# A change to a kernel

A Trainium2 kernel in raw Bass. Each change is traced through the code before it is run; then its result is given, and at the end why.

## The inputs

From the reference program:

~~~python
D_MODEL = 1024
BATCH = 1
SEQ = 2048
DEPTH = 2
N_META = 16
BLOCK = 128
ROPE_THETA = 10000.0
NORM_EPS = 1e-6
NEG_INF = -1e30
A_HEADS = 16
A_KV_HEADS = 2
A_HEAD_DIM = D_MODEL // A_HEADS
A_GROUP = A_HEADS // A_KV_HEADS
A_WINDOW = 128
A_Q_W = A_HEADS * A_HEAD_DIM
A_KV_W = A_KV_HEADS * A_HEAD_DIM
A_QKV = A_Q_W + 2 * A_KV_W
B_HEADS = 16
B_NOPE = 64
B_ROPE = 32
B_V = 64
B_Q_RANK = D_MODEL // 4
B_KV_RANK = D_MODEL // 8
B_IN = B_Q_RANK + B_KV_RANK + B_ROPE
N_GROUPS = 4
EXPERTS_PER_GROUP = 8
N_EXPERTS = N_GROUPS * EXPERTS_PER_GROUP
TOP_K = 2
D_EXPERT = D_MODEL // 4
MOE_BLOCK = 128
N_A_LAYERS = (DEPTH + 1) // 2
N_B_LAYERS = DEPTH // 2
kernel_name = "hybrid_swa_sink_mla_hier_moe_meta"
_drawn_inputs = setup_inputs
def setup_inputs(seed: int = 0) -> dict:
    key = jax.random.key(seed)
    ks = iter(jax.random.split(key, 32))
    f32 = jnp.float32
    def nrm(shape):
        return jax.random.normal(next(ks), shape, f32)
    def dense(shape, fan_in):
        return nrm(shape) * (fan_in ** -0.5)
    def gain(shape):
        return 1.0 + 0.02 * nrm(shape)
    return {
        "x": nrm((BATCH, SEQ, D_MODEL)),
        "meta_tokens": nrm((N_META, D_MODEL)),
        "attn_norm": gain((DEPTH, D_MODEL)),
        "ffn_norm": gain((DEPTH, D_MODEL)),
        "final_norm": gain((D_MODEL,)),
        "a_w_qkv": dense((N_A_LAYERS, D_MODEL, A_QKV), D_MODEL),
        "a_b_qkv": 0.02 * nrm((N_A_LAYERS, A_QKV)),
        "a_sinks": 0.5 * nrm((N_A_LAYERS, A_HEADS)),
        "a_w_o": dense((N_A_LAYERS, A_Q_W, D_MODEL), A_Q_W),
        "a_b_o": 0.02 * nrm((N_A_LAYERS, D_MODEL)),
        "b_w_in": dense((N_B_LAYERS, D_MODEL, B_IN), D_MODEL),
        "b_q_norm": gain((N_B_LAYERS, B_Q_RANK)),
        "b_kv_norm": gain((N_B_LAYERS, B_KV_RANK)),
        "b_w_uq": dense((N_B_LAYERS, B_Q_RANK, B_HEADS * (B_NOPE + B_ROPE)), B_Q_RANK),
        "b_w_ukv": dense((N_B_LAYERS, B_KV_RANK, B_HEADS * (B_NOPE + B_V)), B_KV_RANK),
        "b_w_o": dense((N_B_LAYERS, B_HEADS * B_V, D_MODEL), B_HEADS * B_V),
        "moe_w_group": dense((DEPTH, D_MODEL, N_GROUPS), D_MODEL),
        "moe_b_group": 0.01 * nrm((DEPTH, N_GROUPS)),
        "moe_w_router": dense((DEPTH, D_MODEL, N_EXPERTS), D_MODEL),
        "moe_b_router": 0.01 * nrm((DEPTH, N_EXPERTS)),
        "moe_w_gate": dense((DEPTH, N_EXPERTS, D_MODEL, D_EXPERT), D_MODEL),
        "moe_w_up": dense((DEPTH, N_EXPERTS, D_MODEL, D_EXPERT), D_MODEL),
        "moe_w_down": dense((DEPTH, N_EXPERTS, D_EXPERT, D_MODEL), D_EXPERT),
    }
def setup_inputs(seed=0):
    import zlib
    import numpy as np
    out = dict(_drawn_inputs(seed))
    spreads = {}
    factors = {'final_norm': 2.877,
     'a_sinks': 6.854,
     'b_q_norm': 5.696,
     'b_kv_norm': 6.176,
     'moe_b_group': 3.599}
    for name, (base, spread) in spreads.items():
        noise = np.random.default_rng([zlib.crc32(name.encode()), seed]).standard_normal(out[name].shape)
        drawn = base * np.exp(spread * noise) if base else spread * noise
        out[name] = __import__('jax').numpy.asarray(drawn.astype(out[name].dtype))
    for name, factor in factors.items():
        out[name] = (out[name] * factor).astype(out[name].dtype)
    return out
~~~

## The kernel

This version passes the check below. Parts that the changes do not touch are left out, as marked.

~~~python
import math
from contextlib import ExitStack
import concourse.bass as bass
import numpy as np
from concourse import mybir
F32 = mybir.dt.float32
F32R = mybir.dt.float32r
BF16 = mybir.dt.bfloat16
I32 = mybir.dt.int32
U32 = mybir.dt.uint32
ALU = mybir.AluOpType
ACT = mybir.ActivationFunctionType
AX = mybir.AxisListType
P = 128
D = 1024
DC = D // P
SEQ = 2048
META = 16
NT = 1 + SEQ // P
# ... lines 20 to 22 left out
HEADS, HD = 16, 64
QW, KVW = HEADS * HD, 2 * HD
# ... lines 25 to 43 left out
class At:
    def __init__(self, turn, c, unroll=2):
        self.turn, self.c, self.unroll = turn, c, unroll
# ... lines 47 to 59 left out
    def uses(self):
# ... lines 61 to 69 left out
def over_steps(eng, first, last, loop_from, loop_to, body, unroll=2):
# ... lines 71 to 98 left out
def tile_at(i):
    return slice(i.c, i.c + 1) if i.turn is None else bass.ds(i.n, 1)
def bcast(vec, n):
    return vec.rearrange("(a n) -> a n", a=1).to_broadcast([P, n])
def attention_a(nc, io, dram):
    with ExitStack() as ctx:
# ... lines 105 to 108 left out
        GW = [512, 512, QKV - 1024]
# ... lines 110 to 146 left out
        PRJ = s.ps("PRJ", [P, 512])
        S = s.ps("S", [P, 2, 2, 512])
# ... lines 149 to 188 left out
        with nc.Block() as block:
            @block.sync
            def _(sp):
                sp.dma_start(ident[:, :], io["ident"]).then_inc(early, 16)
                sp.dma_start(gcol[:, :], io["gain_a"]).then_inc(early, 16)
                def load_x(n):
# ... lines 195 to 197 left out
                    if n == 0:
                        sp.wait_ge(zeroed, 1)
                        sp.dma_start(x[0:META, 0, :], io["meta_tokens"]).then_inc(x_in[0], 16)
# ... lines 201 to 222 left out
                for k in range(4):
                    for g in range(2):
                        at = META * (2 * k + g)
                        sp.dma_start(vmeta[at:at + META, k, HD * g:HD * g + HD], v[0:META, 0, HD * g:HD * g + HD]).then_inc(vm_ready, 16)
# ... lines 227 to 233 left out
                for b in range(2):
                    sp.wait_ge(o_out[b], 16 * ((NT + 1 - b) // 2))
            @block.gpsimd
            def _(pool):
# ... lines 238 to 264 left out
                def scale(H):
# ... lines 266 to 272 left out
                    nc.gpsimd.tensor_tensor(pmeta[:, H % 2, :].rearrange("p (h k) -> p h k", k=META), heads[:, :, 0:META],
                                            by.unsqueeze(2).to_broadcast([P, 8, META]), ALU.mult).then_inc(scaled, 1)
# ... lines 275 to 299 left out
            def _(act):
# ... lines 301 to 318 left out
                def raise_k(n):
# ... lines 320 to 327 left out
                    nc.scalar.copy(k_hi[:, n % 4, META + P:BAND], PRJ[:, 0:P]).then_inc(qk_high, 1)
# ... lines 329 to 377 left out
            def _(dve):
# ... lines 379 to 382 left out
                def add(n, g):
# ... lines 384 to 387 left out
                    to, r = slice(512 * g, 512 * g + min(GW[g], QW + KVW - 512 * g)), rstd[:, n % 2:n % 2 + 1]
                    last = nc.vector.scalar_tensor_tensor(out=qk[:, n % 2, to], in0=PRJ[:, 0:to.stop - to.start], scalar=r,
                                                          in1=bqkv[:, to], op0=ALU.mult, op1=ALU.add)
# ... lines 391 to 398 left out
                def lower_k(n):
                    dve.wait_ge(qk_high, 3 * n + 3)
                    last = k_hi[:, n % 4, META + P:BAND].bitcast(F32)
                    if n == 0:
                        for r in range(4):
                            nc.vector.tensor_tensor(k_lo[:, r, 0:META], PRJ[:, 0:META], last[:, 0:META], ALU.subtract)
                    nc.vector.tensor_tensor(k_lo[:, (n + 1) % 4, META:META + P], PRJ[:, 0:P], last, ALU.subtract)
                    nc.vector.tensor_tensor(k_lo[:, n % 4, META + P:BAND], PRJ[:, 0:P], last, ALU.subtract).then_inc(qk_low, 1)
# ... lines 407 to 447 left out
                for q in range(NP + 8):
# ... lines 449 to 451 left out
                    if q < NP:
# ... lines 453 to 456 left out
                        for g in range(2):
                            j = 2 * i + g
                            last = nc.vector.tensor_tensor_reduce(out=z[:, q % 2, g, :], in0=S[:, q % 2, g, 0:BAND], in1=mask[:, min(n, 2), :],
# ... lines 460 to 482 left out
            def _(pe):
# ... lines 484 to 496 left out
                def project(n, g):
                    if g == 0:
                        pe.wait_ge(x_split, 2 * n + 2)
                    elif n >= 1:
# ... lines 501 to 503 left out
                    to, w = PRJ[:, 0:GW[g]], slice(512 * g, 512 * g + GW[g])
                    for c in range(DC):
                        if n == 0 and g == 0:
                            pe.wait_ge(w_split, c + 1)
                        nc.tensor.matmul(to, x_hi[:, c, :], w_hi[:, c, w], start=(c == 0), stop=False)
                        nc.tensor.matmul(to, x_hi[:, c, :], w_lo[:, c, w], start=False, stop=False)
                        last = nc.tensor.matmul(to, x_lo[:, c, :], w_hi[:, c, w], start=False, stop=(c == DC - 1))
# ... lines 511 to 536 left out
                for q in range(NP + 7):
                    n, k = divmod(q, PAIRS)
                    if q < NP:
# ... lines 540 to 545 left out
                        for c, (qs, ks) in enumerate(((q_hi, k_hi), (q_hi, k_lo), (q_lo, k_hi))):
                            for g in range(2):
                                last = nc.tensor.matmul(S[:, q % 2, g, 0:BAND], qs[HD * g:HD * g + HD, n % 2, k, :], ks[HD * g:HD * g + HD, n % 4, :],
# ... lines 549 to 552 left out
                    if 0 <= u < NP:
# ... lines 554 to 559 left out
                        for a in range(4):
                            g, b = divmod(a, 2)
                            last = nc.tensor.transpose(PT[:, i % 2, P * a:P * a + P], prob[:, H % 3, i, g, META + P * b:META + P * b + P], ident[:, :])
# ... lines 563 to 592 left out
def project_and_route(nc, io, dram, keep, layer):
    with ExitStack() as ctx:
# ... lines 595 to 597 left out
        skip = 0 if first else 1
        T = NT - skip
        loop_to = T - 1 - (T - 1 - 4) % 2
        def part(t):
            return t[P * skip:t.shape[0], :]
# ... lines 603 to 617 left out
        info = s.sb("info", [P, NT, 7])
# ... lines 619 to 687 left out
        with nc.Block() as block:
            @block.sync
            def _(sp):
                def weights(c):
                    if c >= 4:
                        sp.wait_ge(w_split, c - 3)
                    if first:
                        for g in range(2):
                            at = QW // 2 * g + HD * c
                            sp.dma_start(wo[HD * g:HD * g + HD, c % 4, :], io["a_w_o"][0, at:at + HD, :]).then_inc(w_in[c % 4], 16)
# ... lines 698 to 713 left out
                def load(i):
# ... lines 715 to 722 left out
                    elif i.turn is None and i.c == 0:
                        sp.dma_start(res[0:META, 0, :], io["meta_tokens"]).then_inc(res_in[0], 16)
# ... lines 725 to 729 left out
                def step(i):
                    if i.turn is None and i.c == 0:
# ... lines 732 to 742 left out
                    if i.turn is None and i.c == 0:
# ... lines 744 to 754 left out
            def _(pool):
# ... lines 756 to 764 left out
                def bias(i):
                    pool.wait_ge(res_in[i.slot], (i.uses + 1) * 16)
                    nc.gpsimd.tensor_tensor(res[:, i.slot, :], res[:, i.slot, :], bo[:, :], ALU.add).then_inc(biased, 1)
                def step(i):
                    if i.turn is None and i.c == 0 and first:
# ... lines 770 to 779 left out
                    if j.turn is None and j.c == -1:
# ... lines 781 to 784 left out
                    if j.live(T):
                        pool.wait_ge(placed, j.count(1, 1))
                        pool.sem_inc(held, 1)
                        for k in range(2):
                            pool.indirect_dma_start(dram["slot"], bass.IndirectOffsetOnAxis(ap=desti[:, j.slot, k:k + 1], axis=0),
# ... lines 790 to 794 left out
            def _(act):
                def split(i):
                    for b in range(2):
                        if b == 0:
                            act.wait_ge(o_in[i.slot], (i.uses + 1) * 16)
# ... lines 800 to 811 left out
                def step(i):
                    k = i.back(2)
                    if i.turn is None and i.c >= T and i.back(1).live(T):
# ... lines 815 to 834 left out
            def _(dve):
# ... lines 836 to 847 left out
                def route(j):
                    if j.turn is None and j.c == 0:
# ... lines 850 to 882 left out
                    about = info[:, skip:NT, :][:, tile_at(j), :].rearrange("p a k -> p (a k)")
# ... lines 884 to 894 left out
                    nc.vector.tensor_scalar(keep["weights"][:, skip:NT, :][:, tile_at(j), :].rearrange("p a k -> p (a k)"), eexp[:, :], esum[:, :], None, ALU.mult)
                    dve.drain().then_inc(weighed, 1)
                def place_tile(j):
                    dve.wait_ge(ranked, j.count(1, 1))
                    if j.after(2):
                        dve.wait_ge(scattered[j.slot], j.uses * 32)
                    about = info[:, skip:NT, :][:, tile_at(j), :].rearrange("p a k -> p (a k)")
# ... lines 902 to 912 left out
                def step(i):
                    j = i.back(1)
                    if j.live(T):
                        dve.wait_ge(rstd_ready, j.count(1, 1))
                        if j.after(2):
                            dve.wait_ge(xn_out[j.slot], j.uses * 16)
# ... lines 919 to 924 left out
                    if i.live(T):
                        for b in range(2):
                            dve.wait_ge(projected, i.count(2, 1 + b))
                            if b == 0:
                                if first:
                                    dve.wait_ge(biased, i.count(1, 1))
                                else:
                                    dve.wait_ge(res_in[i.slot], (i.uses + 1) * 16)
                                if i.after(2):
                                    dve.wait_ge(h_out[i.slot], i.uses * 16)
# ... lines 935 to 948 left out
            def _(pe):
# ... lines 950 to 956 left out
                def products(i, b, c):
                    w = slice(512 * b, 512 * b + 512)
# ... lines 959 to 969 left out
                def logit(j):
                    if j.turn is None and j.c == 0:
# ... lines 972 to 978 left out
                def step(i):
# ... lines 980 to 993 left out
                    if i.turn is None and i.c >= T and j.live(T):
# ... lines 995 to 1004 left out
def experts(nc, io, dram, keep, layer):
    with ExitStack() as ctx:
# ... lines 1007 to 1015 left out
        blocks = s.sb("blocks", [1, EXPERTS])
# ... lines 1017 to 1024 left out
        slot = s.sb("slot", [P, 4, 2, 2], I32)
# ... lines 1026 to 1036 left out
        G = s.ps("G", [P, 2, 512])
        U = s.ps("U", [P, 2, 512])
        Y = s.ps("Y", [P, 2, 512])
# ... lines 1040 to 1061 left out
        def pick(t, e):
            return t[e.c] if e.turn is None else t[bass.ds(e.n, 1)].rearrange("a p n -> (a p) n")
        def pick3(t, e):
            return t[e.c] if e.turn is None else t[bass.ds(e.n, 1)].rearrange("a p c n -> (a p) c n")
        with nc.Block() as block:
            @block.sync
            def _(sp):
# ... lines 1069 to 1074 left out
                def step(e):
                    if e.c == 0 and e.turn is None:
# ... lines 1077 to 1090 left out
                    if layer == 1 and (e.c in (2, 3, 4, 5) if e.turn is None else e.c == 6):
                        t = (e.c + 4) if e.turn is None else e.turn
                        at = slice(t, t + 1) if e.turn is None else bass.ds(t, 1)
                        sp.dma_start(keep["h"][:, at, :].rearrange("p a d -> p (a d)"),
                                     dram["h"][P:ROWS, :].rearrange("(t p) d -> t p d", p=P)[at, :, :].rearrange("a p d -> (a p) d")
# ... lines 1096 to 1104 left out
            def _(pool):
                def gather(e):
# ... lines 1107 to 1110 left out
                    pool.indirect_dma_start(x[:, e.slot4, :], None, dram["xn"],
                                            bass.IndirectOffsetOnAxis(ap=grow[:, e.slot4, 0:1], axis=0)).then_inc(x_in[e.slot4], 16)
                    pool.indirect_dma_start(xr[:, e.slot4, :], None, xn_parts,
                                            bass.IndirectOffsetOnAxis(ap=grow[:, e.slot4, 1:2], axis=0)).then_inc(xr_in[e.slot4], 16)
                def step(e):
# ... lines 1116 to 1121 left out
                    if f.live(EXPERTS):
# ... lines 1123 to 1126 left out
                        pool.indirect_dma_start(dram["y"], bass.IndirectOffsetOnAxis(ap=prow[:, f.slot4, 0:1], axis=0),
                                                y[:, f.slot, :], None, bounds_check=2 * ROWS - 1, oob_is_err=False).then_inc(y_out[f.slot], 16)
                        pool.indirect_dma_start(y_parts, bass.IndirectOffsetOnAxis(ap=prow[:, f.slot4, 1:2], axis=0),
# ... lines 1130 to 1134 left out
            def _(act):
                def step(e):
# ... lines 1137 to 1153 left out
                    if g.live(EXPERTS):
                        if g.after(2):
                            act.wait_ge(y_out[g.slot], g.uses * 32)
# ... lines 1157 to 1162 left out
            def _(dve):
# ... lines 1164 to 1174 left out
                def find_places(e):
                    if e.after(4):
                        dve.wait_ge(y_out[e.slot], (e.uses - 1) * 32)
# ... lines 1178 to 1180 left out
                def along(t, of, width):
                    return t.unsqueeze(2).to_broadcast([1, of, width])
                def across(t, of, width):
                    return t.unsqueeze(1).to_broadcast([1, of, width])
                def list_beyond(k):
# ... lines 1186 to 1191 left out
                    if k == 2:
                        nc.vector.reduce_sum(blocks[:, :], grid[:, :, 0:OVER], AX.X)
                    if k == 3:
                        nc.vector.tensor_tensor(grid[:, :, :], along(index[:, :], EXPERTS, EXPERTS), across(index[:, :], EXPERTS, EXPERTS), ALU.is_ge)
                    if k == 4:
                        nc.vector.tensor_tensor(grid[:, :, :], grid[:, :, :], across(blocks[:, :], EXPERTS, EXPERTS), ALU.mult)
# ... lines 1198 to 1204 left out
                    if k == 8:
                        nc.vector.tensor_tensor(grid[:, :, :], grid[:, :, :], across(blocks[:, :], BEYOND, EXPERTS), ALU.mult)
# ... lines 1207 to 1217 left out
                def step(e):
                    if e.c == 0 and e.turn is None:
# ... lines 1220 to 1234 left out
                    if e.turn is None and 1 <= e.c <= 10:
# ... lines 1236 to 1246 left out
                    if g.live(EXPERTS):
                        if g.after(2):
                            dve.wait_ge(y_out[g.slot], g.uses * 32)
# ... lines 1250 to 1253 left out
            def _(pe):
                pe.wait_ge(consts, 32)
                def step(e):
# ... lines 1257 to 1285 left out
                    if g.live(EXPERTS):
                        pe.wait_ge(d_split, g.count(1, 1))
                        pe.wait_ge(h_ready, g.count(1, 1))
                        for b in range(2):
                            if g.after(1):
                                pe.wait_ge(y_act if b else y_dve, g.count(2 if b else 1, 0))
                            for k in range(FC):
                                hi, lo = h_hi[:, g.slot, k, :], h_lo[:, g.slot, k, :]
                                w = slice(512 * b, 512 * b + 512)
                                to = Y[:, (b + g.c) % 2, :]
                                nc.tensor.matmul(to, hi, wd_hi[:, k, w], start=(k == 0), stop=False)
                                nc.tensor.matmul(to, hi, wd_lo[:, k, w], start=False, stop=False)
                                last = nc.tensor.matmul(to, lo, wd_hi[:, k, w], start=False, stop=(k == FC - 1))
# ... lines 1299 to 1306 left out
def combine_and_project_b(nc, io, dram, keep):
    with ExitStack() as ctx:
# ... lines 1309 to 1372 left out
        h_out, k_out, v_out, q_out = (s.sems(n, 2) for n in ("h_out", "k_out", "v_out", "q_out"))
        def columns(i):
            if i.turn is None:
                return slice(0, META) if i.c == 0 else slice(META + (i.c - 1) * P, META + i.c * P)
            return bass.ds(i.n * P - (P - META), P)
        with nc.Block() as block:
            @block.sync
            def _(sp):
                def load(i):
                    if i.after(2):
                        sp.wait_ge(xn_ready, i.back(2).count(1, 1))
                        sp.wait_ge(h_out[i.slot], i.uses * 16)
# ... lines 1385 to 1402 left out
                def step(i):
# ... lines 1404 to 1407 left out
                    if j.live():
                        sp.wait_ge(k_act, j.count(1, 1))
                        sp.wait_ge(k_dve, j.count(1, 1))
                        n = META if (j.turn is None and j.c == 0) else P
                        for a in range(2):
                            sp.dma_start(dram["kT"].rearrange("(c a) d t -> a d c t", a=2)[a][:, :, columns(j)],
                                         kT[HD * a:HD * a + HD, j.slot, :, 0:n]).then_inc(k_out[j.slot], 16)
                        sp.wait_ge(cT_ready, j.count(1, 1))
# ... lines 1416 to 1423 stand in the diff
                        sp.wait_ge(qT_dve, k.count(2, 2))
                        sp.sem_inc(passed, 1)
                        sp.dma_start(dram["qT"].rearrange("h d (t q) -> t d h q", q=P)[tile_at(k)].rearrange("a d h q -> (a d) h q"),
                                     qT[:, k.slot, :, :]).then_inc(q_out[k.slot], 16)
                    if i.back(-2).live() and i.after(0):
                        load(i.back(-2))
                over_steps(sp, 0, 3 + NT, 4, NT - 5, step, unroll=4)
                for b in range(2):
# ... lines 1432 to 1438 stand in the diff
                nc.gpsimd.memset(half[:, :], -0.5)
                pool.drain()
                def rope(x, rot, out, i, n):
# ... lines 1442 to 1480 left out
                over_steps(pool, -1, 2 + NT, 4, NT - 1, step, unroll=4)
            @block.scalar
            def _(act):
# ... lines 1484 to 1493 left out
                def step(i):
# ... lines 1495 to 1498 left out
                    if i.live():
# ... lines 1500 to 1502 left out
                        if i.turn is None and i.c == 0:
                            raise_win()
                    if j.live():
                        act.wait_ge(kp, j.count(2, 1))
                        if j.after(2):
                            act.wait_ge(k_out[j.slot], j.uses * 48)
# ... lines 1509 to 1515 stand in the diff
                        act.wait_ge(summed, h_next.count(1, 1))
                        nc.scalar.activation(hsq[:, :], h[:, h_next.slot, :], ACT.Square, accum_out=ssq[:, h_next.slot:h_next.slot + 1])
                        act.drain().then_inc(squared, 1)
                    if i.turn is None and i.c == 0:
# ... lines 1520 to 1531 left out
                    if k.live():
                        for a in (0, 2):
                            act.wait_ge(qflipped, k.count(4, a + 1))
                            if a == 0 and k.after(2):
                                act.wait_ge(q_out[k.slot], k.uses * 16)
# ... lines 1537 to 1541 left out
                over_steps(act, -1, 2 + NT, 4, NT - 1, step, unroll=4)
            @block.vector
            def _(dve):
                dve.wait_ge(gain_in, 16)
                def normalise(i):
                    dve.wait_ge(h_in[i.slot], (i.uses + 1) * 16)
                    dve.wait_ge(y_in[i.slot], (i.uses + 1) * 16)
                    for k in range(2):
                        w = keep["weights"][:, :, k][:, tile_at(i)]
# ... lines 1551 to 1573 left out
                def step(i):
                    j = i.back(1)
                    if j.live():
                        dve.wait_ge(cflipped, j.count(1, 1))
                        nc.vector.tensor_copy(ckT[:, :], B[:, 3, 2 * P:3 * P])
                        if j.after(2):
                            dve.wait_ge(k_out[j.slot], j.uses * 48)
# ... lines 1581 to 1585 left out
                    if i.live():
# ... lines 1587 to 1590 left out
                        if i.turn is None and i.c == 0:
                            lower_win()
                    if j.live():
                        dve.wait_ge(kp, j.count(2, 2))
# ... lines 1595 to 1601 stand in the diff
                    if i.turn is None and i.c == 0:
                        lower_ups()
                    k = i.back(2)
                    if k.live():
                        for a in (1, 3):
                            dve.wait_ge(qflipped, k.count(4, a + 1))
                            if a == 1 and k.after(2):
                                dve.wait_ge(q_out[k.slot], k.uses * 16)
                            nc.vector.tensor_copy(qT[:, k.slot, 4 * a:4 * a + 4, :].rearrange("p c t -> p (c t)"), B[0:QD, 4 + a, :]).then_inc(qT_dve, 1)
                    if i.live():
                        if i.turn is None and i.c == 0:
# ... lines 1613 to 1624 left out
                over_steps(dve, -1, 2 + NT, 4, NT - 1, step, unroll=4)
            @block.tensor
            def _(pe):
                pe.wait_ge(ident_in, 16)
                def three(to, hi, lo, w_hi, w_lo, first, end):
                    nc.tensor.matmul(to, hi, w_hi, start=first, stop=False)
                    nc.tensor.matmul(to, hi, w_lo, start=False, stop=False)
                    return nc.tensor.matmul(to, lo, w_hi, start=False, stop=end)
                def step(i):
# ... lines 1634 to 1642 left out
                    if j.live():
                        if j.turn is None and j.c == 0:
                            pe.wait_ge(ups_low, 3)
                        pe.wait_ge(cT_ready, j.count(1, 1))
                        for b in range(2):
                            if j.after(2):
                                pe.wait_ge(qT_dve if b else qT_act, j.back(2).count(2, 1))
                            for cc in range(4):
                                at = P * (4 * b + cc)
                                last = nc.tensor.matmul(B[:, 4 + b, P * cc:P * cc + P], wuk[:, at:at + P], ckT[:, :], start=True, stop=True)
                            last.then_inc(kp, 1)
                        pe.wait_ge(c_low, j.count(1, 1))
                        for b in range(2):
                            if j.after(2):
                                pe.wait_ge(qT_dve if b else qT_act, j.back(2).count(2, 2))
                            w = slice(512 * b, 512 * b + 512)
                            three(B[:, 6 + b, :], cT_hi[:, 2, :], cT_lo[:, 2, :], wuv_hi[:, w], wuv_lo[:, w], True, True).then_inc(vp, 1)
                    if i.live():
                        if i.turn is None and i.c == 0:
# ... lines 1662 to 1679 left out
                    if j.live():
                        for b in range(3):
# ... lines 1682 to 1685 left out
                            for cc in range(2):
                                w = slice(512 * b, 512 * b + 512)
# ... lines 1688 to 1697 left out
                over_steps(pe, 0, 2 + NT, 4, NT - 1, step, unroll=4)
def attention_b(nc, io, dram):
    PAIRS = HEADS // 2
    CK = 4
    NG = (NT - 1) // 4
# ... lines 1703 to 1705 left out
    def chunks_of(t):
        pieces = [(0, META)] + [(META + P * (b - 1), P) for b in range(1, t + 1)]
        return [(pieces[c][0], sum(n for _, n in pieces[c:c + CK])) for c in range(0, t + 1, CK)]
# ... lines 1709 to 1715 stand in the diff
    closes = {(p, g): U for U, (p, g, b) in enumerate(units)}
    scans = []
    for p in range(PAIRS):
# ... lines 1719 to 1723 left out
    for U in range(-1, NU):
        while taken < len(scans) and taken < (6 if U < 0 else min(U + 22, 2 * U + 9)):
# ... lines 1726 to 1728 left out
            if taken == len(scans) or scans[taken][:2] != scan[:2]:
                p, g = scan[:2]
                at = work[U] if U < 0 else work[U + 1]
                at.append(("reduce", p, g))
                at.append(("shift", p, g))
                assert U < 0 or U + 1 < opens[p, g]
    for (p, g), U in closes.items():
# ... lines 1736 to 1740 left out
    with ExitStack() as ctx:
        s = Space(nc, ctx, "ab")
        ident = s.sb("ident", [P, P])
        identb = s.sb("identb", [P, P], BF16)
        mask = s.sb("mask", [P, P], BF16)
        maskT = s.sb("maskT", [P, P], BF16)
# ... lines 1747 to 1749 left out
        v = s.sb("v", [P, 2, 2, NT, HD])
        pT = s.sb("pT", [P, RING, 2, 512])
        acc = s.sb("acc", [P, 2, 2, 512])
        mx = s.sb("mx", [P, 2, NT, NG + 1])
        m = s.sb("m", [P, 2, NT])
        den = s.sb("den", [P, 2, 512])
        o = s.sb("o", [P, 2, 512])
        S = s.ps("S", [P, 2, 512])
# ... lines 1758 to 1763 left out
        v_in = s.sems("v_in", 2)
# ... lines 1765 to 1768 left out
        scored = s.sem("scored")
        exped = s.sem("exped")
        summed = s.sem("summed")
# ... lines 1772 to 1785 stand in the diff
            g, kind, h = i // 4, i // 2 % 2, i % 2
            if kind == 0:
                cols = slice(P * (4 * g + 1), P * (4 * g + 5))
                return q_hi[0:QD, p % 2, h, cols], q_lo[0:QD, p % 2, h, cols]
            cols = slice(META + 512 * g if g else 0, META + 512 * (g + 1))
            r = QD if p < 2 else HD
            return k_hi[0:r, p % 2, h, cols], k_lo[0:r, p % 2, h, cols]
        with nc.Block() as block:
            @block.sync
            def _(sp):
                def load(p):
                    b = p % 2
                    if p >= 2:
                        sp.wait_ge(scored, 2 * PU * (p - 1))
                    for h in range(2):
                        sp.dma_start(k_lo[0:HD, b, h, :].bitcast(F32), dram["kT"][2 * p + h]).then_inc(raw_in[b], 16)
                        if p < 2:
                            sp.dma_start(k_lo[HD:QD, b, h, :].bitcast(F32), dram["kpeT"]).then_inc(raw_in[b], 16)
                        sp.dma_start(q_lo[:, b, h, P:ROWS].bitcast(F32), dram["qT"][2 * p + h][:, P:ROWS]).then_inc(raw_in[b], 16)
                    if p >= 2:
                        sp.wait_ge(summed, PU * (p - 1))
                    for h in range(2):
                        sp.dma_start(v[:, b, h, :, :], dram["v"][2 * p + h]).then_inc(v_in[b], 16)
                oT = dram["oT"].rearrange("(n r) d -> r n d", r=P)
                def load_first(g):
                    qs, ks = slice(P * (4 * g + 1), P * (4 * g + 5)), slice(META + 512 * g if g else 0, META + 512 * (g + 1))
                    for h in range(2):
                        sp.dma_start(q_lo[:, 0, h, qs].bitcast(F32), dram["qT"][h][:, qs]).then_inc(first_in[g], 16)
                        sp.dma_start(k_lo[0:HD, 0, h, ks].bitcast(F32), dram["kT"][h][:, ks]).then_inc(first_in[g], 16)
                        sp.dma_start(k_lo[HD:QD, 0, h, ks].bitcast(F32), dram["kpeT"][:, ks]).then_inc(first_in[g], 16)
                load_first(0)
                sp.dma_start(identb[:, :], io["identb"]).then_inc(consts, 16)
                sp.dma_start(mask[:, :], io["mask_b"]).then_inc(consts, 16)
                sp.dma_start(ident[:, :], io["ident"]).then_inc(consts, 16)
                sp.dma_start(maskT[:, :], io["mask_bT"]).then_inc(consts, 16)
                load_first(1)
                for h in range(2):
                    sp.dma_start(v[:, 0, h, :, :], dram["v"][h]).then_inc(v_in[0], 16)
                for g in range(2, NG):
                    load_first(g)
                load(1)
                for U in range(-1, NU + 8):
                    if U >= PU and U % PU == 0 and U // PU + 1 < PAIRS:
                        load(U // PU + 1)
                    for kind, p, *at in work[U]:
                        if kind == "divide":
                            g = at[0]
# ... lines 1833 to 1838 left out
            def _(pool):
# ... lines 1840 to 1851 left out
                def add(U):
                    p, g, b = units[U]
                    G, n, r = (NG * p + g) % 2, width(U), depth(U)
                    pool.wait_ge(exped, 2 * U + 2)
                    to = acc[0:r, G, :, 512 - n:512]
                    if U == opens[p, g]:
# ... lines 1858 to 1860 left out
                        nc.gpsimd.tensor_copy(to, pT[0:r, U % RING, :, 0:n]).then_inc(added, 1)
                    else:
                        nc.gpsimd.tensor_tensor(to, to, pT[0:r, U % RING, :, 0:n], ALU.add).then_inc(added, 1)
# ... lines 1864 to 1875 left out
            def _(act):
# ... lines 1877 to 1885 left out
                for U in range(NU):
                    p, u = divmod(U, PU)
                    n, r = width(U), depth(U)
# ... lines 1889 to 1891 left out
                    for h in range(2):
                        act.wait_ge(scored, 2 * U + h + 1)
                        nc.scalar.activation(pT[0:r, U % RING, h, 0:n], S[0:r, h, 0:n], ACT.Exp, scale=B_SCALE).then_inc(exped, 1)
# ... lines 1895 to 1902 left out
            def _(dve):
# ... lines 1904 to 1914 left out
                def shift(j, p, g):
                    dve.wait_ge(filled, j + 1)
                    cols = slice(P * (4 * g + 1), P * (4 * g + 5))
                    nc.vector.tensor_scalar(q_hi[QD:QD + 1, p % 2, :, cols], W[QD:QD + 1, j % 2, :, :], -1.0, None, ALU.mult).then_inc(shifted, 1)
                    dve.drain().then_inc(emptied, 1)
                def divide(j, p, g):
                    G = NG * p + g
# ... lines 1922 to 1928 left out
                for U in range(-1, NU + 8):
                    for job in work[U]:
                        kind, *at = job
                        if kind == "scan":
                            scan(index[job], *at)
                        if kind == "reduce":
                            reduce(*at)
                        if kind == "shift":
                            shift(index[job], *at)
                        if kind == "divide":
                            divide(index[job], *at)
            @block.tensor
            def _(pe):
                pe.wait_ge(consts, 16 * 4)
# ... lines 1943 to 1965 stand in the diff
                        pe.wait_ge(emptied, j - 1)
                def scan(j, p, g, t, c):
                    lo, n = chunks_of(t)[c]
                    pe.wait_ge(high, 16 * p + 4 * (g + 1))
                    room(j)
                    diagonal = c == len(chunks_of(t)) - 1
                    for h in range(2):
                        last = nc.tensor.matmul(W[:, j % 2, h, 0:n], q_hi[0:QD, p % 2, h, P * t:P * t + P], k_hi[0:QD, p % 2, h, lo:lo + n],
                                                start=True, stop=not diagonal)
                    if diagonal:
                        d = min(P, n)
                        for h in range(2):
                            last = nc.tensor.matmul(W[:, j % 2, h, n - d:n], identb[:, :], mask[:, 0:d], start=False, stop=True)
# ... lines 1979 to 1987 left out
                def divide(j, p, g):
                    G = NG * p + g
# ... lines 1990 to 1993 left out
                    last.then_inc(filled, 1)
                def attend(U):
                    p, g, b = units[U]
                    n, r, G = width(U), depth(U), NG * p + g
                    pe.wait_ge(exped, 2 * U + 2)
                    if U == opens[p, g]:
                        pe.wait_ge(v_in[p % 2], 32 * (p // 2 + 1))
                        if G >= 2:
                            pe.wait_ge(o_ready, G - 1)
                    for h in range(2):
                        last = nc.tensor.matmul(O[HD * h:HD * h + HD, G % 2, 512 - n:512], v[0:r, p % 2, h, b, :], pT[0:r, U % RING, h, 0:n],
                                                start=(U == opens[p, g]), stop=(U == closes[p, g]), skip_group_check=True)
                    last.then_inc(summed, 1)
                for U in range(-1, NU + 8):
                    if 0 <= U < NU:
                        score(U)
                    for job in work[U]:
                        kind, *at = job
                        if kind == "scan":
                            scan(index[job], *at)
                        if kind == "shift":
                            shift(index[job], *at)
                        if kind == "divide":
                            divide(index[job], *at)
# ... lines 2018 to 2021 left out
def experts_beyond(nc, io, dram, keep, layer):
    extra = keep["extra"]
    def entry(at, most):
        return nc.values_load(extra[0:1, at], min_val=0, max_val=most)
    n = entry(slice(0, 1), BEYOND)
    with nc.If(n > 0):
        with nc.Fori(0, BEYOND // 8) as o:
            with nc.If(n > o * 8):
                with nc.Fori(0, 8) as i:
                    at = o * 8 + i
                    with nc.If(n > at):
                        e = entry(bass.ds(at + 1, 1), EXPERTS - 1)
                        start = entry(bass.ds(at + (1 + BEYOND), 1), EXPERTS * STRIDE)
                        expert_block(nc, io, dram, layer, e, start)
def expert_block(nc, io, dram, layer, e, start):
    with ExitStack() as ctx:
# ... lines 2038 to 2042 left out
        slot = s.sb("slot", [P, 2], I32)
# ... lines 2044 to 2049 left out
        G = s.ps("G", [P, 512])
        U = s.ps("U", [P, 512])
        Y = s.ps("Y", [P, 2, 512])
# ... lines 2053 to 2055 left out
        def of_expert(t):
            return t[bass.ds(e, 1)].rearrange("a p n -> (a p) n")
        with nc.Block() as block:
            @block.sync
            def _(sp):
                sp.dma_start(slot[:, :], dram["slot"][bass.ds(start, P), :]).then_inc(slot_in, 16)
# ... lines 2062 to 2068 left out
            def _(pool):
                pool.wait_ge(slot_in, 16)
                pool.indirect_dma_start(x[:, :], None, dram["xn"], bass.IndirectOffsetOnAxis(ap=slot[:, 0:1], axis=0)).then_inc(x_in, 16)
                pool.wait_ge(y_ready, 2)
                pool.indirect_dma_start(dram["y"], bass.IndirectOffsetOnAxis(ap=slot[:, 1:2], axis=0), y[:, :], None,
# ... lines 2074 to 2114 left out
def finish(nc, io, dram, keep, out):
    with ExitStack() as ctx:
# ... lines 2117 to 2119 left out
        h = s.sb("h", [P, NT - 1 - EARLY, D])
        y = s.sb("y", [P, 8, 2, D])
        hsq = s.sb("hsq", [P, D])
        ssq = s.sb("ssq", [P, NT - 1])
        rstd = s.sb("rstd", [P, NT - 1])
# ... lines 2125 to 2134 left out
        NB = NT - 1
# ... lines 2136 to 2197 left out
def program(nc, io, out):
    dram = {}
    def scratch(name, shape, dt=F32):
        dram[name] = nc.dram_tensor(f"scratch_{name}", shape, dt, kind="Internal").ap()
# ... lines 2202 to 2209 left out
    scratch("v", (HEADS, P, NT, HD))
    with ExitStack() as ctx:
        s = Space(nc, ctx, "keep")
        keep = {"weights": s.sb("weights", [P, NT, 2]), "counts": s.sb("counts", [P, EXPERTS + 1]),
# ... lines 2214 to 2228 left out
def shape_constants():
    pos = np.zeros((NT, P), np.float32)
    pos[0, :META] = np.arange(META)
    pos[1:] = META + np.arange(SEQ).reshape(NT - 1, P)
# ... lines 2233 to 2240 left out
    mask[1:, :, 0:META] = 0
    mask[2, :, META:META + P] = np.where(k > q, 0, MASKED)
    mask[:, :, META + P:] = np.where(k <= q, 0, MASKED)
    pad = (np.arange(ROWS) >= META) & (np.arange(ROWS) < P)
# ... lines 2245 to 2250 left out
    return {
        "ident": np.eye(P, dtype=np.float32),
        "identb": np.eye(P).astype(bf),
# ... lines 2254 to 2262 left out
        "info": info.reshape(NT, P, 7).transpose(1, 0, 2).reshape(P, 7 * NT),
# ... lines 2264 to 2280 left out
~~~

## The check

Each version is built for the chip and then run in the instruction-level simulator with its race detector on. The run must end, and the outputs must be finite and agree with the reference within bounds. A version can fail by a data race, a semaphore race, a deadlock, NaN or inf, wrong values, a read of memory that it has not written, or a refusal by the build. The simulator fills memory that was never written with NaN and refuses most reads of bytes that still belong to an earlier tile.

## Change 1, to the kernel above

~~~diff
--- before.py
+++ after.py
@@ -1416,8 +1416,17 @@
                         sp.dma_start(dram["kpeT"][:, columns(j)], kpeT[:, j.slot, 0:n]).then_inc(k_out[j.slot], 16)
                         sp.wait_ge(v_act, j.count(1, 1))
                         sp.wait_ge(v_dve, j.count(1, 1))
-                        sp.dma_start(dram["v"].rearrange("h p t d -> t p h d")[tile_at(j)].rearrange("a p h d -> (a p) h d"),
-                                     v[:, j.slot, :].rearrange("p (h d) -> p h d", d=HD)).then_inc(v_out[j.slot], 16)
+                        values = v[:, j.slot, :].rearrange("p (h d) -> p h d", d=HD)
+                        blocks = dram["v"].rearrange("h p t d -> t p h d")
+                        if j.turn is None and j.c == 0:
+                            pieces = [(blocks[0][0:META // 2], 0, META // 2), (blocks[0][META // 2:META], META // 2, META)]
+                        elif j.turn is None:
+                            pieces = [(blocks[j.c - 1][META:P], 0, P - META), (blocks[j.c][0:META], P - META, P)]
+                        else:
+                            pieces = [(blocks[bass.ds(j.n - 1, 1)].rearrange("a p h d -> (a p) h d")[META:P], 0, P - META),
+                                      (blocks[bass.ds(j.n, 1)].rearrange("a p h d -> (a p) h d")[0:META], P - META, P)]
+                        for to, at, end in pieces:
+                            sp.dma_start(to, values[at:end]).then_inc(v_out[j.slot], 16)
                     k = i.back(3)
                     if k.live():
                         sp.wait_ge(qT_act, k.count(2, 2))
@@ -1432,7 +1441,7 @@
                     n = (NT + 1 - b) // 2
                     sp.wait_ge(h_out[b], 16 * n)
                     sp.wait_ge(k_out[b], 48 * n)
-                    sp.wait_ge(v_out[b], 16 * n)
+                    sp.wait_ge(v_out[b], 32 * n)
                     sp.wait_ge(q_out[b], 16 * n)
             @block.gpsimd
             def _(pool):
@@ -1509,7 +1518,7 @@
                         nc.scalar.copy(kT[:, j.slot, 0:4, :].rearrange("p c t -> p (c t)"), B[:, 4, :]).then_inc(k_act, 1)
                         act.wait_ge(vp, j.count(2, 1))
                         if j.after(2):
-                            act.wait_ge(v_out[j.slot], j.uses * 16)
+                            act.wait_ge(v_out[j.slot], j.uses * 32)
                         nc.scalar.copy(v[:, j.slot, 0:512], B[:, 6, :]).then_inc(v_act, 1)
                     h_next = i.back(-1)
                     if h_next.live():
@@ -1595,7 +1604,7 @@
                         nc.vector.tensor_copy(kT[:, j.slot, 4:8, :].rearrange("p c t -> p (c t)"), B[:, 5, :]).then_inc(k_dve, 1)
                         dve.wait_ge(vp, j.count(2, 2))
                         if j.after(2):
-                            dve.wait_ge(v_out[j.slot], j.uses * 16)
+                            dve.wait_ge(v_out[j.slot], j.uses * 32)
                         nc.vector.tensor_copy(v[:, j.slot, 512:D], B[:, 7, :]).then_inc(v_dve, 1)
                     if i.back(-1).live():
                         normalise(i.back(-1))
@@ -1709,7 +1718,7 @@
     units = []
     for p in range(PAIRS):
         for g in range(NG):
-            units += [(p, g, b) for b in [*range(1, 4 * g + 5), 0]]
+            units += [(p, g, b) for b in range(4 * g + 5)]
     NU = len(units)
     PU = NU // PAIRS
     opens = {(p, g): U for U, (p, g, b) in reversed(list(enumerate(units)))}
@@ -1772,14 +1781,12 @@
         added = s.sem("added")
         o_ready = s.sem("o_ready")
         o_out = s.sems("o_out", 2)
-        def first_tile(U):
-            p, g, b = units[U]
-            return max(4 * g + 1, b)
         def width(U):
             p, g, b = units[U]
-            return P * (4 * g + 5 - first_tile(U))
+            return 512 - max(0, P * (b - 4 * g) - META)
         def depth(U):
-            return P if units[U][2] > 0 else META
+            p, g, b = units[U]
+            return P if b < 4 * g + 4 else META
         def raw_count(p):
             return 16 * (6 * (p % 2) + 4 * (p // 2))
         def split_piece(p, i):
@@ -1943,23 +1950,26 @@
                 pe.wait_ge(cleared, 1)
                 def score(U):
                     p, g, b = units[U]
-                    n, at = width(U), P * first_tile(U)
-                    kb = slice(META + P * (b - 1), META + P * b) if b else slice(0, P)
+                    n, r = width(U), depth(U)
+                    at = P * (4 * g + 5) - n
+                    kb = slice(P * b, P * b + r)
                     if U == opens[1, 0]:
                         pe.wait_ge(cleared, 2)
                     if U == opens[p, g]:
                         pe.wait_ge(low, 16 * p + 4 * (g + 1))
                         pe.wait_ge(shifted, shift_count[p, g])
-                    diagonal = b >= 4 * g + 1
+                    diagonal = b >= 4 * g
+                    skip = META if b == 4 * g else 0
+                    m = min(n, P - skip)
                     for h in range(2):
-                        to, qs = S[:, h, 0:n], slice(at, at + n)
+                        to, qs = S[0:r, h, 0:n], slice(at, at + n)
                         if U >= 1:
                             pe.wait_ge(exped, 2 * U + h - 1)
                         nc.tensor.matmul(to, k_hi[:, p % 2, h, kb], q_hi[:, p % 2, h, qs], start=True, stop=False)
                         nc.tensor.matmul(to, k_hi[0:QD, p % 2, h, kb], q_lo[:, p % 2, h, qs], start=False, stop=False)
                         last = nc.tensor.matmul(to, k_lo[:, p % 2, h, kb], q_hi[0:QD, p % 2, h, qs], start=False, stop=not diagonal)
                         if diagonal:
-                            last = nc.tensor.matmul(S[:, h, 0:P], identb[:, :], maskT[:, :], start=False, stop=True)
+                            last = nc.tensor.matmul(S[0:r, h, 0:m], identb[:, 0:r], maskT[:, skip:skip + m], start=False, stop=True)
                         last.then_inc(scored, 1)
                 def room(j):
                     if j >= 2:
~~~

### Trace

1. Hunks in order.
 - Sync engine, `combine_and_project_b`: one `v` store per tile becomes two, into rows of DRAM `v` blocks `c-1` and `c`, both on `v_out[j.slot]`.
 - Tail wait on `v_out[b]`: 16n becomes 32n.
 - Scalar and vector waits on `v_out`: `uses * 16` becomes `uses * 32`.
 - `units`: order per group becomes 0..4g+4.
 - `first_tile` is removed; `width` and `depth` get new formulas, which size `S`, `pT`, `acc` and `O`.
 - `score`: new key slice, rows `r`, diagonal from `b >= 4 * g`, and a mask slice with `skip`.

2. New layout of `v`. Tile 0 writes block 0 rows 0:8 and 8:16. Tile 1 writes `values[0:112]` to block 0 rows 16:128 and `values[112:128]` to block 1 rows 0:16. Tile 9 writes block 8 rows 16:128 and block 9 rows 0:16. Tile 16 writes block 15 rows 16:128 and block 16 rows 0:16. The pieces are disjoint, so DMA order among them does not matter. Compact token 128b+r sits at block b, row r, matching `columns`, which starts tile i at 128i-112. Block 16 receives only rows 0:16. Its rows 16:128 had no need of a special writer before, since every tile stored all 128 rows of its block.

3. Can the count on `v_out` be met early? Each use posts 2×16=32. The first reuse of slot 0 is tile 2 and waits 32; tile 4 waits 64; the tail waits 32·9 on slot 0 and 32·8 on slot 1. The next store to a slot follows the writers that wait for the earlier 32, so each wait needs the complete sum. The Trainium skill warns that two DMAs sharing one semaphore make intermediate values meaningless; here only the full sum is awaited. All printed `v_out` waits were changed. This closes.

4. Do the dynamic pieces stay in bounds? In the loop, i starts at 4, so an earlier j is at least a few tiles past 0 and `j.n - 1` is nonnegative. The static branch with `j.c >= 1` gives `blocks[j.c - 1]`; tile 16 gives blocks 15 and 16, and NT is 17. Rows 112:128 of SBUF as a DMA source are partitions in dim 0, which is legal. Closed by the ranges.

5. Widths for g=0: b=0 gives 512; b=1 gives 512-112=400; b=2 gives 272; b=3 gives 144; b=4 gives 16. Depths are 128,128,128,128,16. For g=3, b=0..12 give 512, then 400, 272, 144 and 16. The last `kb` is 2048:2064, exactly the end of the compact keys. The piece awaited by `low >= 16 * p + 4 * (g + 1)` ends at META+512(g+1), which covers block 4g+4.

6. Is the causal mask shifted correctly? For b=4g, the first query has compact position 512g+16 and key r has 512g+r, so r ≤ qi+16 is needed. `maskT[:, 16:128]` over m=112 columns gives that, and later columns see all 128 keys. For b=4g+1, the query offset is 112, position 512g+128, equal to the key start; `maskT[:, 0:128]` is right. For b=4g+4, m=16, and `identb[:, 0:16]` as stationary operand with `maskT[:, 0:16]` gives rows 0:16 of the mask. Operands are bf16, K=128, output [16,16] inside one bank. This closes.

7. Does reordering break accumulation? The opener is now b=0 with width 512 and depth 128, so `start` covers all of `O`'s 512 columns, and the copy into `acc` fills 128×512 per head. Later units add to suffixes. The closer touches only columns 496:512, with 16 rows. The skill says `last_mm` behaves as 0x0, and the printed matmul carries `skip_group_check=True`; earlier columns hold complete sums. `added` and `summed` still get one increment per unit, and 4g+5 units per group are unchanged, so `NU`, `PU`, `opens` and `closes` keep their indices.

8. Are stale rows read in `S` or `pT`? The score matmuls write `S[0:r, h, 0:n]`, the exponential reads the same extent, and `add` and `attend` read `pT[0:r, ..., 0:n]`. The two waits `exped >= 2 * U + h - 1` still protect each `S` half. Closed by the identical extents.

9. Who writes every byte that the attention loads from DRAM `v`? Both `sp.dma_start(v[:, 0, h, :, :], dram["v"][h])` and the copy in `load(p)` take all of `[P, NT, HD]`, hence block 16 rows 16:128 too. From step 2 no printed store fills those 112 rows for any head. `scratch("v", (HEADS, P, NT, HD))` only allocates; lines around it are left out, but no printed line clears the tensor. So the load reads never-written DRAM on every schedule.

10. Does that NaN reach arithmetic? `attend` takes `v[0:r, p % 2, h, b, :]`; block 16 occurs only for g=3, b=16, where r=16. Rows 16:128 of that block are copied to SBUF and not multiplied. Outputs would therefore stay finite. The remaining objection is the read by the DMA itself, which the check names as a failure.

11. Weighing. Masks, extents, accumulation and semaphore sums hold. The one certain defect is the whole-tensor load of `v` in step 9: 112 rows of block 16 per head have lost their only printed writer. Should the simulator let a copy of NaN filler go by, `v[0:r, ...]` with r=16 keeps it out of every product and the version would pass. By the stated rule against reading unwritten memory, the likelier forecast is a refusal at the first `v` load, with considerable doubt.

Verdict before the run: it reads memory that it has not written, or goes out of bounds (chance of passing: 45 in 100).

### Result

The version produced NaN or inf.

~~~text
NonfiniteError: scratch_v has 7168 nan elements, 5.147058823529411%
~~~

## Trying a fix

Step 9 found it. The 7168 elements in `scratch_v` are 112 rows of 64: rows 16:128 of block 16 in one head, 5.147% of the 128·17·64 elements that one `dram["v"][h]` load takes. Each load must take only written rows, with `v_in` recounted.

~~~diff
--- before.py
+++ after.py
@@ -1813,5 +1813,6 @@
                         sp.wait_ge(summed, PU * (p - 1))
                     for h in range(2):
-                        sp.dma_start(v[:, b, h, :, :], dram["v"][2 * p + h]).then_inc(v_in[b], 16)
+                        sp.dma_start(v[:, b, h, 0:NT - 1, :], dram["v"][2 * p + h][:, 0:NT - 1, :]).then_inc(v_in[b], 16)
+                        sp.dma_start(v[0:META, b, h, NT - 1, :], dram["v"][2 * p + h][0:META, NT - 1, :]).then_inc(v_in[b], 16)
                 oT = dram["oT"].rearrange("(n r) d -> r n d", r=P)
                 def load_first(g):
@@ -1828,5 +1829,6 @@
                 load_first(1)
                 for h in range(2):
-                    sp.dma_start(v[:, 0, h, :, :], dram["v"][h]).then_inc(v_in[0], 16)
+                    sp.dma_start(v[:, 0, h, 0:NT - 1, :], dram["v"][h][:, 0:NT - 1, :]).then_inc(v_in[0], 16)
+                    sp.dma_start(v[0:META, 0, h, NT - 1, :], dram["v"][h][0:META, NT - 1, :]).then_inc(v_in[0], 16)
                 for g in range(2, NG):
                     load_first(g)
@@ -2008,5 +2010,5 @@
                     pe.wait_ge(exped, 2 * U + 2)
                     if U == opens[p, g]:
-                        pe.wait_ge(v_in[p % 2], 32 * (p // 2 + 1))
+                        pe.wait_ge(v_in[p % 2], 64 * (p // 2 + 1))
                         if G >= 2:
                             pe.wait_ge(o_ready, G - 1)
~~~

Every loaded `v` row now has a writer, and block 16 is used only with `r` = 16. Four transfers post 64 per head pair, which the changed wait demands. Another wait on `v_in` in left-out lines is unlikely. The new widths, masks and the narrow closing unit had not run before the failed load, so a fault there could still appear; their traced arithmetic holds, which makes a pass likely. Chance of passing: 85 in 100.

The patched version passed the check.

The run confirms the split load and the `v_in` count of 64 per head pair; the patched version was not run on a chip. The patch cures the fault and gives up no part of the change, at the price of two more transfers per pair. The forecast guessed that left-out lines hold no other wait on `v_in`; the pass shows no sign of one. The two load sites were only run together. The printed code shows no other load of `dram["v"]`. The try's "Each load must take only written rows" is too strong as the only way: a store that filled rows 16:128 of block 16 before the loads would also give every loaded row a writer.

## Why change 1 failed

A load may take only bytes that some store has written, even where no product uses the rest. The rule comes from the check: the simulator fills unwritten memory with NaN and does not let a copy of it by. Before the change each tile stored all 128 rows of its own block, which covered block 16.

On a chip the stray rows would be copied but never used: `attend` reads `v[0:r, p % 2, h, b, :]`, and r is 16 for block 16.

The trace in hindsight. The forecast of a failure from unwritten memory was right, though the run files it under NaN or inf. Step 9 decided it.

Step 11's "refusal at the first `v` load" came in the form of a NaN report: the checker reported NaN elements in `scratch_v`. The result also settles that step's doubt, since a copy of the NaN fill is not let by. Step 10 stands: r = 16 keeps those rows out of the products.

Steps 4 and 6 rest partly on left-out lines, the sync engine's binding of `j` and the contents of `mask_bT`. The failing run says nothing about the masks. The patched version keeps those score lines and passes, which bears out the new widths and masks.

To carry over. When a change repacks a scratch tensor so that its last block is only partly written, compare every whole-tensor load with the union of the new stores, even if the arithmetic never uses the leftover rows.
